# A change to a kernel

A Trainium2 kernel in raw Bass. Each change is traced through the code before it is run; then its result is given, and at the end why.

## The inputs

From the reference program:

~~~python
D_MODEL = 2048
BATCH = 1
SEQ = 256
DEPTH = 2
GRID_W = 64
CTX_LEN = 256
N_MIXERS = 2
N_HEADS = 16
N_KV_HEADS = 4
HEAD_DIM = D_MODEL // N_HEADS
KV_GROUP = N_HEADS // N_KV_HEADS
KV_DIM = N_KV_HEADS * HEAD_DIM
QKV_DIM = D_MODEL + 2 * KV_DIM
ROPE_THETA = 10000.0
Q_BLOCK = 128
N_FOURIER_GROUPS = 8
FOURIER_GROUP_DIM = D_MODEL // N_FOURIER_GROUPS
D_FF = 4 * D_MODEL
N_MOD = 6
EPS = 1e-6
N_ATTN_LAYERS = (DEPTH + N_MIXERS - 1) // N_MIXERS
N_FOURIER_LAYERS = DEPTH // N_MIXERS
kernel_name = "hybrid_gqa_fourier_dit_block"
_drawn_inputs = setup_inputs
def setup_inputs(seed: int = 0) -> dict:
    key = jax.random.key(seed)
    ks = jax.random.split(key, 16)
    f32 = jnp.float32
    def normal(k, shape, std):
        return jax.random.normal(k, shape, f32) * std
    return {
        "x": normal(ks[0], (BATCH, SEQ, D_MODEL), 1.0),
        "c": normal(ks[1], (BATCH, D_MODEL), 1.0),
        "ctx": normal(ks[2], (BATCH, CTX_LEN, D_MODEL), 1.0),
        "c_ctx": normal(ks[3], (D_MODEL,), 1.0),
        "ada_w": normal(ks[4], (DEPTH, D_MODEL, N_MOD * D_MODEL), 0.02),
        "ada_b": normal(ks[5], (DEPTH, N_MOD * D_MODEL), 0.05),
        "norm_mix_g": 1.0 + normal(ks[6], (DEPTH, D_MODEL), 0.02),
        "norm_mlp_g": 1.0 + normal(ks[7], (DEPTH, D_MODEL), 0.02),
        "attn_w_qkv": normal(ks[8], (N_ATTN_LAYERS, D_MODEL, QKV_DIM), D_MODEL ** -0.5),
        "attn_q_norm_g": 1.0 + normal(ks[9], (N_ATTN_LAYERS, HEAD_DIM), 0.02),
        "attn_k_norm_g": 1.0 + normal(ks[10], (N_ATTN_LAYERS, HEAD_DIM), 0.02),
        "attn_w_o": normal(ks[11], (N_ATTN_LAYERS, D_MODEL, D_MODEL), D_MODEL ** -0.5),
        "fourier_w_o": normal(ks[12], (N_FOURIER_LAYERS, D_MODEL, D_MODEL), D_MODEL ** -0.5),
        "mlp_w1": normal(ks[13], (DEPTH, D_MODEL, D_FF), D_MODEL ** -0.5),
        "mlp_w2": normal(ks[14], (DEPTH, D_FF, D_MODEL), D_FF ** -0.5),
        "final_norm_g": 1.0 + normal(ks[15], (D_MODEL,), 0.02),
    }
def setup_inputs(seed=0):
    import zlib
    import numpy as np
    out = dict(_drawn_inputs(seed))
    spreads = {}
    factors = {'norm_mix_g': 8.0,
     'norm_mlp_g': 2.786,
     'attn_q_norm_g': 8.0,
     'attn_k_norm_g': 8.0,
     'final_norm_g': 2.774}
    for name, (base, spread) in spreads.items():
        noise = np.random.default_rng([zlib.crc32(name.encode()), seed]).standard_normal(out[name].shape)
        drawn = base * np.exp(spread * noise) if base else spread * noise
        out[name] = __import__('jax').numpy.asarray(drawn.astype(out[name].dtype))
    for name, factor in factors.items():
        out[name] = (out[name] * factor).astype(out[name].dtype)
    return out
~~~

## The kernel

This version passes the check below. Parts that the changes do not touch are left out, as marked.

~~~python
from contextlib import ExitStack
import numpy as np
import concourse.bass as bass
from concourse import mybir
F32 = mybir.dt.float32
F32R = mybir.dt.float32r
ALU = mybir.AluOpType
ACT = mybir.ActivationFunctionType
AX_X = mybir.AxisListType.X
P = 128
D = 2048
KT = D // P
T = 256
HEADS, KV_HEADS, HD = 16, 4, 128
# ... lines 15 to 24 left out
LOOKAHEAD = 4
QKV = 48
# ... lines 27 to 35 stand in the diff
    if l == 0:
        return {(0, 44, 85)[j] + (12 * t) // 5: (v, t) for j, v in enumerate(UP_STEPS[0]) for t in range(KT)}
    return {6 * t: (9, t) for t in range(KT)}
# ... lines 39 to 43 left out
def column_block(p):
    return p % 6 if p < 18 else (4, 5, 0, 1, 2, 3)[p - 18]
# ... lines 46 to 63 stand in the diff
                fourier_w, w1, w2, final_g, ident_in, rope_in, dft_in, out):
    stack = ExitStack()
    base = [(nc.sbuf_base + 31) // 32 * 32]
    def place(name, shape, dt, at):
        return nc.alloc_sbuf_tensor_at(name, shape, dt, offset=at)
    def sb(name, shape, dt=F32):
        at = base[0]
# ... lines 71 to 73 left out
    hh_at = base[0]
    hh = sb("hh", [P, KT, 2, T], F32R)
    xT = place("xT", [P, KT, 2, T], F32, hh_at)[:, :, 1, :]
    h_hi, h_lo = hh[:, :, 0, :], hh[:, :, 1, :]
    shared = base[0]
    base[0] += 65536
    raw = sb("raw", [P, RAW, 2, NC])
# ... lines 81 to 86 stand in the diff
    ones = sb("ones", [P, P])
    bias_col = sb("bias_col", [P, 192])
    mod_col = sb("mod_col", [P, 192])
    modc_col = sb("modc_col", [P, 32])
    misc = sb("misc", [P, N_MISC])
    silu = sb("silu", [P, KT, 32])
    ada_rows = sb("ada_rows", [P, 2 * T])
# ... lines 94 to 98 left out
    q_rs = sb("q_rs", [P, HEADS, 2])
    a_col = sb("a_col", [P, 6, KT])
# ... lines 101 to 109 stand in the diff
    c_rows = place("c_rows", [P, 2, D], F32, shared + 32768)
    xn_in = place("xn_in", [P, 2, D], F32, shared + 49152)
    k_acc = place("k_acc", [P, 4, 512], F32, shared + 32768)
    v_acc = place("v_acc", [P, 4, 512], F32, shared + 40960)
# ... lines 114 to 123 left out
    kT = place("kT", [P, KV_HEADS, 2 * T], F32, shared)
    qT = place("qT", [P, HEADS, T], F32, shared + 8192)
# ... lines 126 to 141 left out
    y_rows = place("y_rows", [P, 2, D], F32, shared + 16384)
    hT = place("hT", [P, 4, 2, T], F32, shared + 36864)
    xn = place("xn", [P, 2, D], F32, shared + 49152)
    ps = stack.enter_context(nc.psum_tensor("ps", [P, 8, 512], F32))
# ... lines 146 to 152 stand in the diff
    ctx_rows_in = sem("ctx_rows_in")
    rope_in_sem = sem("rope_in_sem")
# ... lines 155 to 160 left out
    ada_mm = sem("ada_mm")
    rows_copied = sem("rows_copied")
    col_mm = sem("col_mm")
    prod_done = sem("prod_done")
    acc_out = sem("acc_out")
    acc_add = sem("acc_add")
# ... lines 167 to 171 left out
    x_T_out = sem("x_T_out")
    ctx_T = sem("ctx_T")
    ctx_T_out = sem("ctx_T_out")
# ... lines 175 to 179 left out
    epi_done = sem("epi_done")
    head_T = sem("head_T")
# ... lines 182 to 187 stand in the diff
    biased = sem("biased")
    hi_ready = sem("hi_ready")
    lo_ready = sem("lo_ready")
    slice_done = sem("slice_done")
    ada_used = sem("ada_used")
    mod_ready = sem("mod_ready")
# ... lines 194 to 204 left out
    score_ready = sem("score_ready")
    max_ready = sem("max_ready")
    exp_ready = sem("exp_ready")
    prob_ready = sem("prob_ready")
    probT_ready = sem("probT_ready")
    probT_out = sem("probT_out")
    pv_ready = sem("pv_ready")
    o_hi_ready = sem("o_hi_ready")
    o_ready = sem("o_ready")
    bank_full = sem("bank_full")
    gated_ready = sem("gated_ready")
    x_blk = sem("x_blk")
# ... lines 217 to 247 left out
    ada_v = [ada_w[l].rearrange("(t p) (m n) -> m t p n", p=P, n=D) for l in range(2)]
# ... lines 249 to 254 left out
    def _(sp):
        def load_piece(piece, src):
            if piece >= RAW:
                sp.wait_ge(lo_ready, 2 * (piece - RAW) + 2)
            sp.dma_start(raw[:, piece % RAW, :, :], src).then_inc(raw_in[piece % RAW], 16)
        def load_columns(piece, src):
            if piece >= RAW:
                sp.wait_ge(lo_ready, 2 * (piece - RAW) + 2)
# ... lines 263 to 272 stand in the diff
                sp.dma_start(gains[:, 0, :], q_g[0].partition_broadcast(P)).then_inc(rope_in_sem, 16)
                sp.dma_start(gains[:, 1, :], k_g[0].partition_broadcast(P)).then_inc(rope_in_sem, 16)
# ... lines 275 to 284 left out
            for k in range(FT):
                load_piece(P_DOWN[l] + k, w2_v[l][k])
# ... lines 287 to 311 stand in the diff
        def split_hi(s):
            piece = s // 2
# ... lines 314 to 316 left out
            elif s >= SPLIT:
                act.wait_ge(prod_done, products_before((s - SPLIT) // 2 + 1) if s < QKV + 2 else 64)
            act.activation(w_hi[:, s % SPLIT, :], raw[:, piece % RAW, s % 2, :], ACT.Copy).then_inc(hi_ready, 1)
        def accumulator(cb, tt):
            return (k_acc[:, tt, :], v_acc[:, tt, :])[cb - 4] if cb >= 4 else q_acc[:, tt, 512 * cb:512 * (cb + 1)]
        act.dma_start(vec_rows[0:16, 3, :], c[0].rearrange("(t p) -> t p", p=P)).then_inc(c_in, 16)
        act.dma_start(vec_rows[16:32, 3, :], c_ctx.rearrange("(t p) -> t p", p=P)).then_inc(c_in, 16)
        for tt in range(2):
            act.dma_start(x_tm[:, tt, :], x[0, tt * P:(tt + 1) * P, :]).then_inc(x_in, 16)
# ... lines 326 to 332 left out
        def square_in(st):
            if st < 2:
                act.wait_ge(x_in, 32)
            else:
                act.wait_ge(ctx_rows_in, 16)
            src = x_tm if st < 2 else c_rows
            for b in range(4):
                j = 4 * st + b
                if j >= 2:
                    act.wait_ge(xs_done, j - 1)
                act.activation(sq_in[:, j % 2, :], src[:, st % 2, 512 * b:512 * (b + 1)], ACT.Square,
                               accum_out=ss_in[:, j:j + 1]).then_inc(xs_done, 1)
        def root_in(st):
            act.wait_ge(xss_ready, st + 1)
            act.activation(rst_in[:, st, 1:2], rst_in[:, st, 0:1], ACT.Sqrt,
                           bias=eps_col[:, 1:2]).then_inc(xroot_ready, 1)
        for st in range(2):
            square_in(st)
            root_in(st)
        for i in range(8):
# ... lines 353 to 361 stand in the diff
                act.wait_ge(col_mm, g)
            act.activation(ada_rows[:, :], ps[:, 6 + g % 2, :], ACT.Copy).then_inc(rows_copied, 1)
        def shape(g, n):
            src, dst, shift = ((xT, h_hi, mod_col), (ctxT, hc_hi, modc_col))[n]
            act.wait_ge(a_ready, 2 * g + n + 1)
            if g == 0 and n == 1:
                act.wait_ge(ctx_T_out, 8)
            for kt in range(4 * g, 4 * g + 4):
                act.activation(src[:, kt, :], src[:, kt, :], ACT.Identity, bias=shift[:, kt:kt + 1],
                               scale=a_col[:, n, kt:kt + 1]).then_inc(mod_done, 1)
            act.wait_ge(mod_done, 4 * (2 * g + n + 1))
            act.activation(dst[:, 4 * g:4 * g + 4, :], src[:, 4 * g:4 * g + 4, :], ACT.Copy).then_inc(hhi_ready, 1)
        def first_copy(r):
            p, cb, tt = product_at(r)
            act.wait_ge(prod_done, r + 1)
# ... lines 377 to 390 left out
        def q_squares(b):
            for tt in range(2):
                act.wait_ge(acc_add, 56 + 2 * b + tt - 15)
# ... lines 394 to 398 left out
        def heads_out(i, bank):
            act.wait_ge(head_T, i + 1)
            src = ps[:, bank, :].rearrange("p (h t) -> p h t", h=4)
            if i < 4:
                dst = kT[:, :, i * P:(i + 1) * P]
            else:
                b, tt = (i - 4) // 2, i % 2
# ... lines 406 to 417 stand in the diff
                split_hi(2 * p + 2)
                split_hi(2 * p + 3)
            if g < 3 and i == 5:
# ... lines 421 to 427 left out
                shape(g + 1, 1)
                if g == 0:
                    first_copy(15)
# ... lines 431 to 436 stand in the diff
                heads_out(0, 6)
                heads_out(1, 7)
# ... lines 439 to 447 left out
        def row_out(i, blocks, bank0):
            for b in blocks:
                act.wait_ge(row_T, 4 * ROWS[i] + b + 1)
                act.activation(g_row[:, 512 * b:512 * (b + 1)], ps[:, bank0 + b, :], ACT.Copy).then_inc(row_ready, 1)
        for n in range(38):
            if n < 32:
# ... lines 454 to 457 left out
                act.activation(prob[:, n % 3, :], ps[:, 4 + n % 2, :], ACT.Exp, bias=nmax[:, n, 1:2],
                               scale=q_rs[:, h, tt:tt + 1], accum_out=nmax[:, n, 2:3]).then_inc(exp_ready, 1)
            m = n - 1
# ... lines 461 to 466 stand in the diff
                act.wait_ge(probT_ready, m + 1)
                if h >= 2:
# ... lines 469 to 480 stand in the diff
            if n >= 8 and n % 2 == 0:
                split_hi(52 + (n - 8) // 2)
# ... lines 483 to 492 stand in the diff
            if 8 * q + j >= 2:
# ... lines 494 to 496 left out
        def root_of(q, tt):
            act.wait_ge(ss_ready, 2 * q + tt + 1)
            act.activation(rstd[:, tt, 1:2], rstd[:, tt, 0:1], ACT.Sqrt, bias=eps_col[:, 2:3],
                           scale=1.0 / D).then_inc(root_ready, 1)
# ... lines 501 to 524 left out
        for l in range(2):
            if l == 1:
# ... lines 527 to 534 left out
                for g in range(9):
                    if g < 8:
                        for nt in range(2):
# ... lines 538 to 540 left out
                            act.activation(z_hi[:, g % 2, nt, :], ps[:, 2 * (g % 2) + nt, :], ACT.Copy).then_inc(zhi_ready, 1)
# ... lines 542 to 545 left out
                    if g >= 1:
                        act.wait_ge(y_mm, g)
                        act.activation(h_hi[:, 2 * g - 2:2 * g, :], ps[:, 4 + (g - 1) % 2, :].rearrange("p (a t) -> p a t", a=2),
                                       ACT.Copy, scale=1.0 / T).then_inc(yhi_ready, 1)
# ... lines 550 to 553 left out
            if l == 0:
                for k in range(12):
# ... lines 556 to 561 stand in the diff
            q = 2 * l
            stage_end(q, 2 * P_UP[l])
            first = 2 * P_UP[l]
            shift = mod_col[:, 96 * l + 48:96 * l + 64]
# ... lines 566 to 571 left out
            def b_half(blk):
# ... lines 573 to 575 left out
                act.activation(rows, ps[:, bank0:bank0 + 4, T:2 * T], ACT.Copy).then_inc(b_out, 1)
# ... lines 577 to 599 left out
            def u_hi(i):
# ... lines 601 to 604 left out
                slot = 2 * (i % 8)
# ... lines 606 to 615 left out
            for s in range(124):
# ... lines 617 to 621 left out
                if l == 0 and s == 44:
                    act.wait_ge(ulo_ready, 8)
                    act.dma_start(late_row[0:1, :], ada_b[1:2, 2 * D:3 * D]).then_inc(bias_in, 16)
# ... lines 625 to 628 left out
        for tt in range(2):
# ... lines 630 to 634 left out
    def _(dve):
        def split_lo(s):
            dve.wait_ge(hi_ready, s + 1)
# ... lines 638 to 648 stand in the diff
                    dve.wait_ge(col_T, COLS[before] + 1)
                if v == 1:
                    dve.wait_ge(head_T, 12)
                if v == 7:
                    dve.wait_ge(ulo_ready, 22)
            if n > 0:
                dve.wait_ge(ada_used, n)
            col = silu[:, t, 0:1]
            if t == 0:
                ins = nc.vector.tensor_scalar(sum_of(v)[:, :], ring(slot), col, None, ALU.mult)
            else:
                ins = nc.vector.scalar_tensor_tensor(sum_of(v)[:, :], ring(slot), col, sum_of(v)[:, :],
# ... lines 661 to 667 stand in the diff
            lay, m = SUMS[v]
            col = 96 * lay + 16 * m
            dve.wait_ge(col_T, COLS[v] + 1)
# ... lines 671 to 677 stand in the diff
        def step(ins):
# ... lines 679 to 683 left out
        nc.vector.memset(silu[:, :, :], 0.0).then_inc(silu_zero, 1)
        nc.vector.memset(ones[:, :], 1.0).then_inc(ones_set, 1)
        nc.vector.memset(eps_col[:, 0:1], EPS * HD).then_inc(eps_set, 1)
        nc.vector.memset(eps_col[:, 1:2], EPS * D).then_inc(eps_set, 1)
# ... lines 688 to 690 left out
        nc.vector.tensor_tensor(pick[:, :].rearrange("p (h v) -> p h v", h=2), corners[:, 0, :, 0:2], corners[:, 1, :, 0:2],
                                ALU.add).then_inc(pick_ready, 1)
# ... lines 693 to 701 left out
        def normed_in(st):
            src, dst = (x_tm, xn_in) if st < 2 else (c_rows, c_rows)
# ... lines 704 to 709 left out
        def take_mods(g):
            dve.wait_ge(col_mm, g + 1)
            if g == 0:
                dve.wait_ge(vec_ready, 3)
            cols = ps[:, 6 + g % 2, 0:16].rearrange("p (m f h v) -> p v m h f", f=2, m=2, h=2, v=2)
            for v, dst in enumerate((mod_col, modc_col)):
                for m in range(2):
                    at = slice(16 * m + 4 * g, 16 * m + 4 * g + 4)
                    nc.vector.tensor_tensor(dst[:, at].rearrange("p (h f) -> p h f", h=2), cols[:, v, m],
                                            bias_col[:, at].rearrange("p (h f) -> p h f", h=2), ALU.add).then_inc(start_mods, 1)
            dve.wait_ge(start_mods, 4 * g + 4)
            for v, dst in enumerate((mod_col, modc_col)):
                nc.vector.scalar_tensor_tensor(a_col[:, v, 4 * g:4 * g + 4], dst[:, 16 + 4 * g:20 + 4 * g], 1.0,
                                               misc[:, V_MIX + 4 * g:V_MIX + 4 * g + 4], ALU.add, ALU.mult).then_inc(a_ready, 1)
        def lower(g, n):
            src, hi, lo = ((xT, h_hi, h_lo), (ctxT, hc_hi, hc_lo))[n]
            kts = slice(4 * g, 4 * g + 4)
            dve.wait_ge(hhi_ready, 2 * g + n + 1)
            nc.vector.tensor_tensor(lo[:, kts, :], src[:, kts, :], hi[:, kts, :].bitcast(F32),
                                    ALU.subtract).then_inc(h_ready, 1)
# ... lines 730 to 733 left out
        def tables():
            dve.wait_ge(rope_in_sem, 48)
            for qk in range(2):
# ... lines 737 to 740 left out
                dst = tab[:, qk, 1].rearrange("p t (i e) -> p t i e", e=2)
# ... lines 742 to 745 left out
        def rotate(flat, qk, tt, slot):
            src = flat.rearrange("p (h d) -> p h d", h=4)
# ... lines 748 to 770 left out
        def q_epilogue(b, tt):
            if tt == 0:
                dve.wait_ge(q_root, b + 1)
                step(nc.vector.reciprocal(q_rs[:, 4 * b:4 * b + 4, :], q_rs[:, 4 * b:4 * b + 4, :]))
            if b or tt:
                dve.wait_ge(epi_done, 3 + 2 * b + tt)
            rotate(q_acc[:, tt, 512 * b:512 * (b + 1)], 0, tt, tt).then_inc(epi_done, 1)
# ... lines 778 to 780 left out
        normed_in(1)
# ... lines 782 to 813 stand in the diff
                    q_epilogue(0, 0)
# ... lines 815 to 818 left out
                if g < 3 and r % 16 == 13:
                    lower(g + 1, 0)
                if g < 3 and r % 16 == 15:
                    lower(g + 1, 1)
        split_lo(46)
# ... lines 824 to 830 stand in the diff
            if n < 32:
                h, tt = n // 2, n % 2
                dve.wait_ge(score_ready, n + 1)
# ... lines 834 to 836 left out
            m = n - 1
# ... lines 838 to 861 stand in the diff
            cols = slice(512 * nb, 512 * (nb + 1))
# ... lines 863 to 872 left out
            nc.vector.tensor_tensor(gated[:, j % 2, :], ps[:, bank, :], g_row[:, cols], ALU.mult).then_inc(gated_ready, 1)
            dve.wait_ge(gated_ready, 8 * q + j + 1)
            nc.vector.tensor_tensor(x_tm[:, tt, cols], x_tm[:, tt, cols], gated[:, j % 2, :], ALU.add).then_inc(x_blk, 1)
# ... lines 876 to 914 left out
        for l in range(2):
            if l == 1:
# ... lines 917 to 937 left out
                split_lo(2 * P_WO[1] + 3)
            first = 2 * P_WO[l]
            v = 2 if l == 0 else 8
# ... lines 941 to 951 stand in the diff
                        ada_step(v, s // 2)
                    split_lo(first + s + LOOKAHEAD)
                ada_step(v, 14)
# ... lines 955 to 961 stand in the diff
                    gain_tm(2, V_MLP + KT, 160, 8)
# ... lines 963 to 970 left out
            def add_halves(blk):
# ... lines 972 to 974 left out
                nc.vector.tensor_tensor(rows, ps[:, bank0:bank0 + 4, 0:T], rows, ALU.add).then_inc(ab_ready, 1)
# ... lines 976 to 993 left out
            def u_lo(i):
                slot = 2 * (i % 8)
# ... lines 996 to 1017 left out
        for tt in range(2):
# ... lines 1019 to 1023 left out
    def _(pe):
        mm = nc.tensor.matmul
# ... lines 1026 to 1029 left out
        def tile_out(bank0, j):
            return ps[:, bank0 + j // 2, (j % 2) * T:(j % 2 + 1) * T]
        def product(r):
# ... lines 1033 to 1039 stand in the diff
                pe.wait_ge(acc_add, r - 21)
            hi, lo = (h_hi, h_lo) if tt < 2 else (hc_hi, hc_lo)
# ... lines 1042 to 1046 left out
                ins = three(ps[:, r % 6, :], hi[:, kt, tok], lo[:, kt, tok], w_hi[:, sl % SPLIT, w], w_lo[:, sl % SPLIT, w],
                            k == 0, k == 3)
# ... lines 1049 to 1056 stand in the diff
            m, q = q // 4, q % 4
            for k in range(4):
                for h in range(2):
                    j = 32 * (2 * (k % 2) + h)
                    ins = mm(ps[j:j + 32, 6 + g % 2, m * T:(m + 1) * T], silu[:, 4 * q + k, :], w[:, k, h, :],
                             start=(q == 0 and k < 2), stop=(q == 3 and k >= 2), skip_group_check=True)
            ins.then_inc(ada_mm, 1)
        def ada_cols(g):
# ... lines 1065 to 1070 stand in the diff
            if i < 4:
                src = k_acc[:, i, :]
            else:
                b, tt = (i - 4) // 2, i % 2
                src = q_acc[:, tt, 512 * b:512 * (b + 1)]
            for h in range(4):
                ins = nc.tensor.transpose(ps[:, bank, h * P:(h + 1) * P], src[:, h * HD:(h + 1) * HD], ident[:, :])
            ins.then_inc(head_T, 1)
        def wo_half(half, k, tt):
            sl = QKV + 16 * half + k
            if tt == 0:
                pe.wait_ge(lo_ready, sl + 1)
                if half == 0:
                    pe.wait_ge(o_ready, k + 1)
            tok = slice(tt * P, (tt + 1) * P)
            for nb in range(2):
                w = slice(512 * nb, 512 * (nb + 1))
                ins = three(ps[:, 4 * half + 2 * tt + nb, :], h_hi[:, k, tok], h_lo[:, k, tok], w_hi[:, sl % SPLIT, w],
                            w_lo[:, sl % SPLIT, w], k == 0, k == KT - 1)
                if k == KT - 1 and (tt == 0 or nb == 0):
                    ins.then_inc(bank_full, 1)
            if tt == 1:
                ins.then_inc(slice_done, 1)
        def wo_last():
            for tt in range(2):
                tok = slice(tt * P, (tt + 1) * P)
                for nb in range(2):
                    w = slice(512 * nb, 512 * (nb + 1))
                    for k in (KT - 2, KT - 1):
                        sl = QKV + 16 + k
                        pe.wait_ge(lo_ready, sl + 1)
                        dst = ps[:, 4 + 2 * tt + nb, :]
# ... lines 1103 to 1105 left out
                        mm(dst, h_hi[:, k, tok], w_lo[:, sl % SPLIT, w], start=False, stop=False, skip_group_check=True)
                        ins = mm(dst, h_lo[:, k, tok], w_hi[:, sl % SPLIT, w], start=False, stop=(k == KT - 1), skip_group_check=True)
                    if tt == 0 or nb == 0:
# ... lines 1109 to 1115 stand in the diff
        def turn_row(v, blocks, bank0):
            pe.wait_ge(biased, ROWS[v] + 1)
            for b in blocks:
                mm(ps[:, bank0 + b, :], ones[:, :], sum_of(v)[:, 512 * b:512 * (b + 1)], start=True, stop=True).then_inc(row_T, 1)
        def bank_of(tt, nb):
            return ps[:, 4 * (1 - tt) + nb, :]
        def rows_bank(s, k, tt, nb, start, stop, frees=0):
# ... lines 1123 to 1144 left out
        def turn_x(q, tt, i, bank, wait_bank=None):
# ... lines 1146 to 1151 left out
        def up_slice(l, blk, p):
            s = 2 * P_UP[l] + 8 * blk + p
            pe.wait_ge(lo_ready, s + 1)
            for a in range(2):
                k = 2 * p + a
                for j in range(4):
                    bank = 4 * (blk % 2) + j
                    w = slice(512 * a + P * j, 512 * a + P * (j + 1))
                    mm(ps[:, bank, :].rearrange("p (a t) -> p a t", a=2), w_hi[:, s % SPLIT, w], hh[:, k, :, :], start=(k == 0), stop=False,
                       skip_group_check=True)
                    ins = mm(ps[:, bank, 0:T], w_lo[:, s % SPLIT, w], h_hi[:, k, :], start=False, stop=(k == KT - 1),
                             skip_group_check=True)
# ... lines 1164 to 1170 left out
        for i in range(8):
            pe.wait_ge(xn_made, 3 + i // 4)
            if i >= 4:
                pe.wait_ge(x_T_out, i - 3)
# ... lines 1175 to 1181 left out
        for i, n in enumerate((96, 96, 64)):
            nc.tensor.transpose(ps[:, 7, i * P:i * P + n], vec_rows[0:n, i, :], ident[0:n, 0:n]).then_inc(vec_T, 1)
        for n in range(4, 8):
# ... lines 1185 to 1204 stand in the diff
                    pe.wait_ge(vec_ready, 3)
                ada_piece(8 * (g + 1) + ADA_AFTER.index(j))
# ... lines 1207 to 1212 left out
            if r == 58:
                pe.wait_ge(head_T_out, 1)
                turn_heads(2, 6)
                pe.wait_ge(head_T_out, 2)
                turn_heads(3, 7)
        pe.wait_ge(head_T_out, 3)
# ... lines 1219 to 1253 stand in the diff
            if n >= 4 and n % 2 == 0 and n < 36:
                h = (n - 4) // 2
# ... lines 1256 to 1276 stand in the diff
                def stage1(g):
                    pe.wait_ge(hl_ready, 8 + g + 1)
# ... lines 1279 to 1286 left out
                def stage2(g):
                    pe.wait_ge(z_ready, 2 * g + 2)
                    if g == 0:
                        pe.wait_ge(row_ready, 4 * ROWS[6] + 2)
# ... lines 1291 to 1313 left out
                pe.wait_ge(x_blk, 8 + 8)
# ... lines 1315 to 1322 left out
                turn_row(6, range(2, 4), 4)
            if l == 0:
                pe.wait_ge(row_ready, 4)
# ... lines 1326 to 1332 stand in the diff
                pe.wait_ge(y_ready, 8)
                pe.wait_ge(row_ready, 4 * ROWS[6] + 4)
                for k in range(KT - 2):
# ... lines 1336 to 1338 left out
            def turn_pair(i):
                if i >= 4:
                    pe.wait_ge(hT_ready, 2 * (8 * q + i - 4) + 2)
                for tt in range(2):
# ... lines 1343 to 1354 stand in the diff
                if blk == 1:
# ... lines 1356 to 1384 left out
def constants():
    ident = np.eye(P, dtype=np.float32)
# ... lines 1387 to 1418 left out
~~~

## The check

Each version is built for the chip and then run in the instruction-level simulator with its race detector on. The run must end, and the outputs must be finite and agree with the reference within bounds. A version can fail by a data race, a semaphore race, a deadlock, NaN or inf, wrong values, a read of memory that it has not written, or a refusal by the build. The simulator fills memory that was never written with NaN and refuses most reads of bytes that still belong to an earlier tile.

## Change 1, to the kernel above

~~~diff
--- before.py
+++ after.py
@@ -27,9 +27,9 @@
 P_WO = (24, 168)
 P_UP = (40, 184)
 P_DOWN = (104, 248)
-SUMS = [(0, 3), (0, 2), (0, 4), (1, 0), (0, 5), (1, 1), (1, 2), (1, 3), (1, 4), (1, 5)]
-ROWS = {1: 0, 4: 1, 6: 2, 9: 3}
-COLS = {0: 0, 2: 1, 3: 2, 5: 3, 7: 4, 8: 5}
+SUMS = [(0, 2), (0, 3), (0, 4), (1, 0), (0, 5), (1, 1), (1, 2), (1, 3), (1, 4), (1, 5)]
+ROWS = {0: 0, 4: 1, 6: 2, 9: 3}
+COLS = {1: 0, 3: 1, 5: 2, 7: 3, 8: 4}
 UP_STEPS = {0: (3, 4, 5), 1: (9,)}
 ADA_AFTER = (1, 2, 4, 5, 7, 8, 10, 11)
 def step_slices(l):
@@ -46,18 +46,20 @@
 def product_at(r):
     p = max(p for p in range(24) if products_before(p) <= r)
     return p, column_block(p), r - products_before(p)
-def start_entry(n):
-    return n
-def vector_entry(i):
-    return 32 + i
 def start_slot(n):
-    return start_entry(n) % 3, start_entry(n) // 3 + 1
+    return n if n < 7 else (n - 7) % 3
 def vector_slot(i):
-    if i < 16:
-        return vector_entry(i) % 3, vector_entry(i) // 3 + 1
-    return i % 2, 17 + (i - 16) // 2
-STARTS = {start_entry(n): n for n in range(32)}
-VECTORS = {vector_entry(i): i for i in range(16)}
+    if i < 8:
+        return (7, 3)[i % 2]
+    if 32 <= i < 48:
+        return (8, 0, 1, 4, 5)[(i - 32) % 5]
+    return i % 2
+def start_count(n):
+    return sum(start_slot(m) == start_slot(n) for m in range(n + 1))
+def vector_count(i):
+    return sum(start_slot(m) == vector_slot(i) for m in range(32)) + sum(vector_slot(m) == vector_slot(i) for m in range(i + 1))
+def summed_before(i):
+    return i if i < 32 else i - 16
 V_C, V_CC, V_MIX, V_MLP = 0, 16, 32, 64
 N_MISC = 96
 def layer_block(nc, x, c, ctx_in, c_ctx, ada_w, ada_b, norm_mix_g, norm_mlp_g, w_qkv, q_g, k_g, w_o,
@@ -81,6 +83,7 @@
     w_hi = sb("w_hi", [P, SPLIT, NC], F32R)
     w_lo = sb("w_lo", [P, SPLIT, NC], F32R)
     ada_raw = sb("ada_raw", [P, 2, D])
+    ada_sum_at = base[0]
     ada_sum = sb("ada_sum", [P, D])
     g_row = sb("g_row", [P, D])
     ident = sb("ident", [P, P])
@@ -101,9 +104,13 @@
     eps_col = sb("eps_col", [P, 3])
     assert base[0] <= nc.sbuf_usable_end, base[0]
     def ring(slot):
-        return ada_raw[:, slot, :] if slot < 2 else g_row[:, :]
-    vec_rows = place("vec_rows", [P, 4, P], F32, shared)
-    sq_in = place("sq_in", [P, 2, 512], F32, shared + 8192)
+        if slot < 3:
+            return ada_raw[:, slot, :] if slot < 2 else g_row[:, :]
+        return spare[slot - 3][:, :]
+    vec_rows = place("vec_rows", [P, 4, P], F32, ada_sum_at + 4096)
+    sq_in = place("sq_in", [P, 2, 512], F32, ada_sum_at)
+    spare = [place(f"spare{i}", [P, D], F32, at) for i, at in enumerate(
+        (shared, shared + 8192, shared + 16384, shared + 24576, hh_at, shared + 49152))]
     hc = place("hc", [P, KT, 2, T], F32R, shared)
     ctxT = place("ctxT", [P, KT, 2, T], F32, shared)[:, :, 1, :]
     hc_hi, hc_lo = hc[:, :, 0, :], hc[:, :, 1, :]
@@ -146,7 +153,7 @@
     def sem(name):
         return stack.enter_context(nc.semaphore(name))
     raw_in = [sem(f"raw_in{i}") for i in range(RAW)]
-    ada_in = [sem(f"ada_in{i}") for i in range(3)]
+    ada_in = [sem(f"ada_in{i}") for i in range(9)]
     c_in = sem("c_in")
     small_in = sem("small_in")
     x_in = sem("x_in")
@@ -182,6 +189,7 @@
     head_T_out = sem("head_T_out")
     inv_ready = sem("inv_ready")
     col_T = sem("col_T")
+    scale_ready = sem("scale_ready")
     row_T = sem("row_T")
     row_ready = sem("row_ready")
     bias_in = sem("bias_in")
@@ -263,10 +271,11 @@
             dst = raw[:, piece % RAW, :, :].rearrange("p h (k n) -> p (h k) n", k=2)
             sp.dma_start(dst, src).then_inc(raw_in[piece % RAW], 16)
         sp.dma_start(ident[:, :], ident_in).then_inc(c_in, 16)
-        sp.wait_ge(x_in, 32)
-        sp.dma_start(c_rows[:, :, :], ctx_in[0].rearrange("(a p) d -> p a d", p=P)).then_inc(ctx_rows_in, 16)
+        sp.wait_ge(ada_mm, 5)
         for p in range(24):
             load_columns(p, wqkv_v[p // 6, column_block(p)])
+            if p == 0:
+                sp.dma_start(c_rows[:, :, :], ctx_in[0].rearrange("(a p) d -> p a d", p=P)).then_inc(ctx_rows_in, 16)
             if p == 14:
                 sp.wait_ge(prod_done, 32)
                 sp.dma_start(rope[:, :, :, :], rope_in.rearrange("a (t p) d -> p a t d", p=P)).then_inc(rope_in_sem, 16)
@@ -287,25 +296,46 @@
         sp.wait_ge(out_done, 16 * 8)
     @block.gpsimd
     def _(pool):
-        def load(entry, slot, src):
-            if entry >= 3:
-                if entry - 3 in STARTS:
-                    pool.wait_ge(ada_mm, STARTS[entry - 3] + 1)
-                else:
-                    pool.wait_ge(ada_used, VECTORS[entry - 3] + 1)
-            pool.dma_start(ring(slot) if len(src.shape) == 2 else ring(slot).rearrange("p (k c) -> p k c", k=4), src).then_inc(ada_in[slot], 16)
         def load_start(n):
-            load(start_entry(n), start_slot(n)[0], start_v[n // 8, n % 8 // 4, n % 4])
+            if n >= 10:
+                pool.wait_ge(ada_mm, n - 2)
+            elif n >= 7:
+                pool.wait_ge(ada_mm, n - 6)
+            dst = ring(start_slot(n)).rearrange("p (k c) -> p k c", k=4)
+            pool.dma_start(dst, start_v[n // 8, n % 8 // 4, n % 4]).then_inc(ada_in[start_slot(n)], 16)
         def load_vector(i):
             lay, m = SUMS[i // KT]
-            if i < 16:
-                load(vector_entry(i), vector_slot(i)[0], ada_v[lay][m, i % KT])
+            if i < 2:
+                pool.wait_ge(prod_done, 16)
+            elif i == 8:
+                pool.wait_ge(ada_mm, 32)
+            elif i == 9:
+                pool.wait_ge(ada_mm, 30)
+            elif i < 32:
+                pool.wait_ge(ada_used, i - 1)
+            elif i == 32:
+                pool.wait_ge(head_T, 12)
+            elif i < 35:
+                pool.wait_ge(ada_used, i - 2)
+            elif i < 37:
+                pool.wait_ge(score_ready, 32)
+            elif i < 48:
+                pool.wait_ge(ada_mm, i - 4)
+            elif i < 50:
+                pool.wait_ge(ada_mm, i - 4)
             else:
-                pool.wait_ge(ada_used, i - 2 if i < 18 else i - 1)
-                pool.dma_start(ring(i % 2), ada_v[lay][m, i % KT]).then_inc(ada_in[i % 2], 16)
-        for n in range(32):
+                pool.wait_ge(ada_used, i - 17)
+            pool.dma_start(ring(vector_slot(i)), ada_v[lay][m, i % KT]).then_inc(ada_in[vector_slot(i)], 16)
+        for n in range(19):
             load_start(n)
-        for i in range(160):
+        load_vector(0)
+        load_vector(1)
+        for a in range(6):
+            load_start(19 + 2 * a)
+            load_start(20 + 2 * a)
+            load_vector(2 + a)
+        load_start(31)
+        for i in range(8, 160):
             load_vector(i)
     @block.scalar
     def _(act):
@@ -353,9 +383,6 @@
             act.wait_ge(x_T, i + 1)
             act.activation(xT[:, 2 * i:2 * i + 2, :], ps[:, i % 4, :].rearrange("p (a t) -> p a t", a=2),
                            ACT.Copy).then_inc(x_T_out, 1)
-        for st in range(2, 4):
-            square_in(st)
-            root_in(st)
         def rows_out(g):
             act.wait_ge(ada_mm, 8 * g + 8)
             if g:
@@ -406,12 +433,14 @@
                 dst = qT[:, 4 * b:4 * b + 4, tt * P:(tt + 1) * P]
             act.activation(dst, src, ACT.Copy).then_inc(head_T_out, 1)
         rows_out(0)
+        shape(0, 0)
         split_hi(0)
         split_hi(1)
-        shape(0, 0)
+        for st in range(2, 4):
+            square_in(st)
+            root_in(st)
         split_hi(2)
         split_hi(3)
-        shape(0, 1)
         for p in range(22):
             g, i = p // 6, p % 6
             if p:
@@ -431,6 +460,8 @@
             elif g == 0:
                 for r in range(products_before(p), products_before(p + 1)):
                     first_copy(r)
+                if p == 1:
+                    shape(0, 1)
             if p == 19:
                 k_squares()
             if p == 20:
@@ -461,6 +492,10 @@
             if 0 <= m < 32:
                 act.wait_ge(inv_ready, m + 1)
                 act.activation(prob[:, m % 3, :], prob[:, m % 3, :], ACT.Copy, scale=nmax[:, m, 3:4]).then_inc(prob_ready, 1)
+            if n >= 5 and n % 2 == 1 and n < 37:
+                h = (n - 5) // 2
+                act.wait_ge(pv_ready, h + 1)
+                act.activation(h_hi[:, h, :], ps[:, 7, 0:T], ACT.Copy).then_inc(o_hi_ready, 1)
             m = n - 2
             if 0 <= m < 32:
                 h, tt = m // 2, m % 2
@@ -469,12 +504,8 @@
                     act.wait_ge(pv_ready, h - 1)
                 act.activation(probT[:, h % 2, :, tt * P:(tt + 1) * P],
                                ps[:, 6, :].rearrange("p (s q) -> p s q", s=4), ACT.Copy).then_inc(probT_out, 1)
-            if n in (3, 4, 6, 7, 9, 10):
-                heads_out(6 + (3, 4, 6, 7, 9, 10).index(n), 6)
-            if n >= 5 and n % 2 == 1 and n < 37:
-                h = (n - 5) // 2
-                act.wait_ge(pv_ready, h + 1)
-                act.activation(h_hi[:, h, :], ps[:, 7, 0:T], ACT.Copy).then_inc(o_hi_ready, 1)
+            if n in (1, 3, 5, 7, 9, 11):
+                heads_out(6 + n // 2, 7)
             if n in (1, 3):
                 split_hi(47 + n)
                 split_hi(48 + n)
@@ -483,10 +514,10 @@
             if n in (2, 4):
                 q_squares(1 + n // 2)
             if n == 20:
-                act.wait_ge(ada_used, 16)
+                act.wait_ge(ada_mm, 32)
                 act.dma_start(g_row[0:1, :], ada_b[0:1, 2 * D:3 * D]).then_inc(bias_in, 16)
         split_hi(67)
-        row_out(1, range(4), 4)
+        row_out(0, range(4), 4)
         def square_bank(q, j):
             tt, nb, bank = bank_at(q, j)
             act.wait_ge(x_blk, 8 * q + j + 1)
@@ -556,6 +587,8 @@
                     split_hi(first + 16 + k + LOOKAHEAD)
                     if 2 <= k < 6:
                         square_bank(0, k - 2)
+                act.wait_ge(ada_mm, 48)
+                act.activation(ada_rows[:, :], ps[:, 0, :], ACT.Copy).then_inc(rows_copied, 1)
             else:
                 for s in range(28):
                     split_hi(first + s + LOOKAHEAD)
@@ -638,11 +671,12 @@
             nc.vector.tensor_tensor(w_lo[:, s % SPLIT, :], raw[:, s // 2 % RAW, s % 2, :],
                                     w_hi[:, s % SPLIT, :].bitcast(F32), ALU.subtract).then_inc(lo_ready, 1)
         def ada_step(v, t):
-            n = KT * v + t
-            slot, count = vector_slot(n)
-            dve.wait_ge(ada_in[slot], 16 * count)
+            i = KT * v + t
+            n = summed_before(i)
+            slot = vector_slot(i)
+            dve.wait_ge(ada_in[slot], 16 * vector_count(i))
             if t == 0:
-                before = {2: 0, 3: 2, 4: 3, 5: 4, 6: 5, 8: 6, 9: 8}.get(v)
+                before = {3: 0, 4: 3, 5: 4, 6: 5, 8: 6, 9: 8}.get(v)
                 if before in ROWS:
                     dve.wait_ge(row_T, 4 * ROWS[before] + 4)
                 if before in COLS:
@@ -661,7 +695,7 @@
                                                      ALU.mult, ALU.add)
             ins.then_inc(ada_used, 1)
         def add_bias(v, row):
-            dve.wait_ge(ada_used, KT * v + KT)
+            dve.wait_ge(ada_used, summed_before(KT * v) + KT)
             dve.wait_ge(bias_in, 16 * (ROWS[v] + 1))
             nc.vector.tensor_tensor(sum_of(v)[0:1, :], sum_of(v)[0:1, :], row[0:1, :], ALU.add).then_inc(biased, 1)
         def take_col(v, bank):
@@ -671,7 +705,10 @@
             nc.vector.tensor_tensor(mod_col[:, col:col + 16], ps[:, bank, 0:16], bias_col[:, col:col + 16],
                                     ALU.add).then_inc(mod_ready, 1)
         def gain_tm(q, g0, col, v):
-            dve.wait_ge(mod_ready, COLS[v] + 1)
+            if v in COLS:
+                dve.wait_ge(mod_ready, COLS[v] + 1)
+            else:
+                dve.wait_ge(scale_ready, 1)
             nc.vector.scalar_tensor_tensor(a_col[:, q + 2, :], mod_col[:, col:col + 16], 1.0, misc[:, g0:g0 + KT], ALU.add,
                                            ALU.mult).then_inc(a_ready, 1)
         steps = [0]
@@ -782,32 +819,34 @@
         for i, (dst, w) in enumerate(((bias_col[:, 0:96], 96), (bias_col[:, 96:192], 96), (misc[:, 32:96], 64))):
             dve.wait_ge(vec_T, 3)
             nc.vector.tensor_copy(dst, ps[:, 7, i * P:i * P + w]).then_inc(vec_ready, 1)
+        take_mods(0)
+        split_lo(0)
+        split_lo(1)
+        lower(0, 0)
         total_in(2)
         normed_in(2)
         total_in(3)
         normed_in(3)
-        take_mods(0)
-        split_lo(0)
-        split_lo(1)
-        lower(0, 0)
         split_lo(2)
         split_lo(3)
-        for i in range(8):
-            dve.wait_ge(ctx_T, i + 1)
-            nc.vector.tensor_copy(ctxT[:, 2 * i:2 * i + 2, :],
-                                  ps[:, i % 4, :].rearrange("p (a t) -> p a t", a=2)).then_inc(ctx_T_out, 1)
-        lower(0, 1)
         for p in range(22):
             g, i = p // 6, p % 6
             if p:
                 split_lo(2 * p + 2)
                 split_lo(2 * p + 3)
-            if p == 18:
+            if p == 2:
+                for i in range(8):
+                    dve.wait_ge(ctx_T, i + 1)
+                    nc.vector.tensor_copy(ctxT[:, 2 * i:2 * i + 2, :],
+                                          ps[:, 4 + i % 2, :].rearrange("p (a t) -> p a t", a=2)).then_inc(ctx_T_out, 1)
+                lower(0, 1)
+            if p == 17:
                 tables()
-            if p >= 18:
-                for t in ((0, 1, 2), (3, 4), (5, 6), (7, 8))[p - 18]:
-                    ada_step(0, t)
+            if p in (18, 20):
+                ada_step(0, 8 + (p - 18) // 2)
             for r in range(products_before(p), products_before(p + 1)):
+                if g in (1, 2) and r % 16 in (4, 7, 10, 13):
+                    ada_step(0, 4 * (g - 1) + (r % 16 - 4) // 3)
                 if p == 19:
                     k_epilogue(r - 52)
                 if p == 21 and r == 59:
@@ -824,7 +863,7 @@
         split_lo(47)
         q_epilogue(0, 1)
         add_product(60)
-        taken = 9
+        taken = 10
         for n in range(38):
             if 1 <= n <= 3:
                 add_product(60 + n)
@@ -838,24 +877,22 @@
             if 0 <= m < 32:
                 dve.wait_ge(exp_ready, m + 1)
                 nc.vector.reciprocal(nmax[:, m, 3:4], nmax[:, m, 2:3]).then_inc(inv_ready, 1)
+            if n in (2, 4):
+                split_lo(46 + n)
+                split_lo(47 + n)
+            if n >= 9 and n % 2 == 1:
+                split_lo(52 + (n - 9) // 2)
+            if n in (0, 2, 4, 6, 8, 10):
+                q_epilogue(1 + n // 4, n // 2 % 2)
             if n >= 5 and n % 2 == 1 and n < 37:
                 h = (n - 5) // 2
                 dve.wait_ge(o_hi_ready, h + 1)
                 nc.vector.tensor_tensor(h_lo[:, h, :], ps[:, 7, 0:T], h_hi[:, h, :].bitcast(F32), ALU.subtract).then_inc(o_ready, 1)
-            if n in (1, 3):
-                split_lo(47 + n)
-                split_lo(48 + n)
-            if n >= 8 and n % 2 == 0:
-                split_lo(52 + (n - 8) // 2)
-            if n in (0, 1, 3, 4, 6, 7):
-                q_epilogue(*{0: (1, 0), 1: (1, 1), 3: (2, 0), 4: (2, 1), 6: (3, 0), 7: (3, 1)}[n])
-            if n == 14:
-                take_col(0, 7)
-            while taken < 32 and taken - 9 < 23 * (n + 1) // 34:
+            while taken < 32 and taken - 10 < (n - 3) * 22 // 31 and (taken < 16 or n >= 12):
                 ada_step(taken // 16, taken % 16)
                 taken += 1
-            if n == 35:
-                add_bias(1, g_row)
+            if n == 30:
+                add_bias(0, g_row)
         split_lo(67)
         def gate_bank(q, j):
             tt, nb, bank = bank_at(q, j)
@@ -941,11 +978,10 @@
             if l == 0:
                 for k in range(12):
                     split_lo(first + 16 + k + LOOKAHEAD)
-                    ada_step(v, k)
                     if 1 <= k < 5:
                         gate_bank(0, k - 1)
-                for t in range(12, 16):
-                    ada_step(v, t)
+                    if k == 8:
+                        take_col(1, 1)
             else:
                 for s in range(28):
                     if s % 2 == 0:
@@ -955,7 +991,13 @@
                 ada_step(v, 15)
             q = 2 * l
             def scales():
-                take_col(v, 0 if l == 0 else 7)
+                if l == 0:
+                    dve.wait_ge(col_mm, 5)
+                    nc.vector.tensor_tensor(mod_col[:, 64:80].rearrange("p (j f) -> p j f", j=4),
+                                            ps[:, 0, 0:16].rearrange("p (f j) -> p j f", j=4),
+                                            bias_col[:, 64:80].rearrange("p (j f) -> p j f", j=4), ALU.add).then_inc(scale_ready, 1)
+                else:
+                    take_col(v, 7)
                 if l == 0:
                     gain_tm(0, V_MLP, 64, 2)
                 else:
@@ -1033,7 +1075,9 @@
             p, cb, tt = product_at(r)
             g = p // 6
             if r < 4:
-                pe.wait_ge(ctx_T_out, 5 + r)
+                pe.wait_ge(x_T_out, 8)
+            elif r < 6:
+                pe.wait_ge(ctx_T_out, 3 + r)
             elif 6 <= r < 22:
                 pe.wait_ge(acc_out, r - 5)
             elif r >= 22:
@@ -1049,8 +1093,8 @@
             ins.then_inc(prod_done, 1)
         def ada_piece(n):
             g, q = n // 8, n % 8
-            slot, count = start_slot(n)
-            pe.wait_ge(ada_in[slot], 16 * count)
+            slot = start_slot(n)
+            pe.wait_ge(ada_in[slot], 16 * start_count(n))
             if g >= 2 and q == 0:
                 pe.wait_ge(start_mods, 4 * (g - 2) + 4)
             w = ring(slot).rearrange("p (k h c) -> p k h c", k=4, h=2)
@@ -1065,6 +1109,19 @@
             pe.wait_ge(rows_copied, g + 1)
             for f in range(4):
                 ins = mm(ps[:, 6 + g % 2, 4 * f:4 * f + 4], ada_rows[:, f * P:(f + 1) * P], pick[:, :], start=True, stop=True)
+            ins.then_inc(col_mm, 1)
+        def scale_piece(t):
+            slot = vector_slot(32 + t)
+            pe.wait_ge(ada_in[slot], 16 * vector_count(32 + t))
+            for j in range(4):
+                ins = mm(ps[32 * j:32 * j + 32, 0, :], silu[:, t, :], ring(slot)[:, 512 * j:512 * (j + 1)], start=(t == 0),
+                         stop=(t == KT - 1), skip_group_check=True)
+            ins.then_inc(ada_mm, 1)
+        def scale_cols():
+            pe.wait_ge(rows_copied, 5)
+            heads = ident[:, :].rearrange("p (j r) -> p j r", r=32)[:, :, 0]
+            for f in range(4):
+                ins = mm(ps[:, 0, 4 * f:4 * f + 4], ada_rows[:, f * P:(f + 1) * P], heads, start=True, stop=True)
             ins.then_inc(col_mm, 1)
         def turn_heads(i, bank):
             pe.wait_ge(epi_done, i + 1)
@@ -1109,7 +1166,7 @@
                         ins.then_inc(bank_full, 1)
             ins.then_inc(slice_done, 1)
         def turn_col(v, bank):
-            pe.wait_ge(ada_used, KT * (v + 1))
+            pe.wait_ge(ada_used, summed_before(KT * v) + KT)
             for f in range(KT):
                 ins = mm(ps[:, bank, f:f + 1], sum_of(v)[:, f * P:(f + 1) * P], ones[:, 0:1], start=True, stop=True)
             ins.then_inc(col_T, 1)
@@ -1185,20 +1242,21 @@
             ada_piece(n)
         pe.wait_ge(pick_ready, 1)
         ada_cols(0)
-        for i in range(8):
+        def turn_ctx(i):
             pe.wait_ge(xn_made, 7 + i // 4)
-            if i < 4:
-                pe.wait_ge(x_T_out, i + 5)
-            else:
-                pe.wait_ge(ctx_T_out, i - 3)
+            if i >= 2:
+                pe.wait_ge(ctx_T_out, i - 1)
             for k in range(2):
                 for tt in range(2):
                     f = 2 * i + k
-                    ins = nc.tensor.transpose(ps[:, i % 4, k * T + tt * P:k * T + (tt + 1) * P], c_rows[:, tt, f * P:(f + 1) * P],
+                    ins = nc.tensor.transpose(ps[:, 4 + i % 2, k * T + tt * P:k * T + (tt + 1) * P], c_rows[:, tt, f * P:(f + 1) * P],
                                               ident[:, :])
             ins.then_inc(ctx_T, 1)
         for r in range(61):
             product(r)
+            if r == 3:
+                for i in range(8):
+                    turn_ctx(i)
             g, j = r // 16, r % 16
             if g < 3 and j in ADA_AFTER:
                 if g == 0 and j == ADA_AFTER[0]:
@@ -1219,35 +1277,37 @@
         turn_heads(4, 6)
         pe.wait_ge(head_T_out, 4)
         turn_heads(5, 7)
+        def score(n):
+            h, tt = n // 2, n % 2
+            if n % 8 == 0:
+                pe.wait_ge(head_T_out, 6 + n // 4)
+            if n < 2:
+                pe.wait_ge(acc_add, 43 + n)
+            else:
+                pe.wait_ge(exp_ready, n - 1)
+            mm(ps[:, 4 + n % 2, :], qT[:, h, tt * P:(tt + 1) * P], kT[:, h // 4, :], start=True, stop=True).then_inc(score_ready, 1)
+        score(0)
         for n in range(38):
-            if n < 32:
-                h, tt = n // 2, n % 2
-                if n % 8 == 0:
-                    pe.wait_ge(head_T_out, 6 + n // 4)
-                if n < 2:
-                    pe.wait_ge(acc_add, 43 + n)
-                else:
-                    pe.wait_ge(exp_ready, n - 1)
-                mm(ps[:, 4 + n % 2, :], qT[:, h, tt * P:(tt + 1) * P], kT[:, h // 4, :], start=True, stop=True).then_inc(score_ready, 1)
+            if n + 1 < 32:
+                score(n + 1)
             if n < 3:
                 product(61 + n)
             if n == 36:
                 pe.wait_ge(exp_ready, 32)
-                turn_row(1, range(2), 4)
+                turn_row(0, range(2), 4)
                 pe.wait_ge(probT_out, 32)
-                turn_row(1, range(2, 3), 4)
+                turn_row(0, range(2, 3), 4)
             if n >= 6:
-                k, half = (n - 6) // 2, n % 2
                 if n == 6:
                     pe.wait_ge(acc_add, 48)
-                wo_half(0, k, half)
-            m = n - 2
+                wo_half(0, (n - 6) // 2, n % 2)
+            m = n - 1
             if 0 <= m < 32:
                 pe.wait_ge(prob_ready, m + 1)
                 if m >= 1:
                     pe.wait_ge(probT_out, m)
-                if m in (0, 2, 3, 5, 6, 8, 9):
-                    pe.wait_ge(head_T_out, {0: 5, 2: 7, 3: 8, 5: 9, 6: 10, 8: 11, 9: 12}[m])
+                else:
+                    pe.wait_ge(head_T_out, 5)
                 for st in range(4):
                     ins = nc.tensor.transpose(ps[:, 6, st * P:(st + 1) * P], prob[:, m % 3, st * P:(st + 1) * P], ident[:, :])
                 ins.then_inc(probT_ready, 1)
@@ -1256,21 +1316,18 @@
                 pe.wait_ge(probT_out, 2 * h + 2)
                 if h:
                     pe.wait_ge(o_ready, h)
-                else:
-                    pe.wait_ge(head_T_out, 6)
-                if n == 14:
-                    pe.wait_ge(mod_ready, 1)
+                if n <= 12:
+                    pe.wait_ge(head_T_out, 6 + n // 2)
                 for st in range(4):
                     ins = mm(ps[:, 7, 0:T], v_acc[:, st, (h // 4) * HD:(h // 4 + 1) * HD], probT[:, h % 2, st, :], start=(st == 0),
                              stop=(st == 3))
                 ins.then_inc(pv_ready, 1)
-            if n == 13:
-                pe.wait_ge(o_ready, 5)
-                turn_col(0, 7)
-            if n in (3, 4, 6, 7, 9, 10):
-                pe.wait_ge(probT_out, n - 1)
-                turn_heads(6 + (3, 4, 6, 7, 9, 10).index(n), 6)
-        turn_row(1, range(3, 4), 4)
+            if n in (1, 3, 5, 7, 9, 11):
+                pe.wait_ge(head_T_out, 6 if n == 1 else 6 + n // 2)
+                if n >= 5:
+                    pe.wait_ge(o_ready, (n - 3) // 2)
+                turn_heads(6 + n // 2, 7)
+        turn_row(0, range(3, 4), 4)
         for l in range(2):
             q = 2 * l
             if l == 1:
@@ -1326,7 +1383,16 @@
                 for k in range(KT - 2):
                     for tt in range(2):
                         wo_half(1, k, tt)
+                    if k == 2:
+                        pe.wait_ge(x_blk, 1)
+                    if k >= 2:
+                        for t in range((k - 2) * KT // 12, (k - 1) * KT // 12):
+                            scale_piece(t)
+                    if k == 8:
+                        pe.wait_ge(x_blk, 2)
+                        turn_col(1, 1)
                 wo_last()
+                scale_cols()
             else:
                 first = 2 * P_WO[l]
                 pe.wait_ge(z_ready, 16)
@@ -1343,12 +1409,16 @@
                     turn_x(q, tt, i, 4 + i % 4)
             v = 2 if l == 0 else 8
             pe.wait_ge(x_blk, 8 * q + 4)
-            turn_col(v, 0 if l == 0 else 7)
             if l == 0:
                 pe.wait_ge(x_blk, 8)
+            else:
+                turn_col(v, 7)
             for i in range(3):
                 turn_pair(i)
-            pe.wait_ge(mod_ready, COLS[v] + 1)
+            if l == 0:
+                pe.wait_ge(scale_ready, 1)
+            else:
+                pe.wait_ge(mod_ready, COLS[v] + 1)
             turn_pair(3)
             pe.wait_ge(x_blk, 8 * q + 8)
             for blk in range(16):
~~~

### Trace

**1. Hunks in order.**
- `SUMS`, `ROWS`, `COLS`: sums 0 and 1 swap; modulation 2 becomes a row, 3 a column, sum 2 leaves `COLS`.
- Slot helpers: nine ring slots, with `start_count`, `vector_count`, `summed_before`.
- SBUF: `vec_rows`, `sq_in` move into `ada_sum`; six `spare` places over `shared` and `hh_at`.
- Semaphores: `ada_in` has nine entries; `scale_ready` is new.
- SP: `c_rows` load goes after piece 0; first wait is `ada_mm` 5.
- Pool: new load order and waits.
- ACT: context squares later; `shape(0, 1)` moves into the `p == 1` trip; attention order, `h_hi`, `heads_out` on bank 7; extra `ada_rows` copy.
- DVE: context copies and `lower(0, 1)` move into `p == 2`; vector steps respaced; `scales()` reads bank 0.
- PE: first products wait on other counts; `turn_ctx` after product 3 on banks 4 and 5; `scale_piece`, `scale_cols`; scores one trip ahead.

**2. Are the start loads safe?** Pieces 0 to 6 take slots 0 to 6, bytes `shared` to `shared + 32768` for slots 3 to 6. Piece 7 takes slot 0 after `ada_mm` 1, piece 10 slot 0 after `ada_mm` 8, piece 31 slot 0 after `ada_mm` 29, which covers piece 28. Each wait covers the previous tenant. `ctxT` later overwrites slots 3 to 6, but only after `ctx_T`, raised on PE behind pieces 0 to 7; the Trainium skill's TensorE page says matmuls complete in program order. Closed.

**3. Does `ada_sum` hold its new tenants?** `sq_in` is 2*512*4 = 4096 bytes at offset 0, `vec_rows` 4*128*4 = 2048 at 4096; `ada_sum` has 8192. The first printed `ada_step(0, 0)` stands at r = 20, after the vector-row transposes. They fit.

**4. Vector loads.** Vector 0 enters slot 7 (first 8192 bytes of `hh`, kt 0 to 3) and vector 1 slot 3 (same kt of `hc`) after `prod_done` 16, the end of group 0. Vector 2 waits `ada_used` 1, vector 8 `ada_mm` 32 (piece 31), vector 9 `ada_mm` 30 (piece 29). Vector 37 reuses slot 8 after `ada_mm` 33, vector 48 slot 0 after `ada_mm` 44 (vector 43), vector 50 after `ada_used` 33 (vector 48). Counts hold. Whether `sum_of(1)` shares `shared + 49152` with slot 8 stands in lines left out.

**5. Can the Pool queue stall PE?** Vector 2 sits between starts 20 and 21 and needs `ada_used` 1, raised by DVE at r = 20. PE needs piece 21 only after r = 24. Start 31 follows vector 7, which needs `ada_used` 6 at r = 39; piece 31 is due after r = 43. No cycle there.

**6. PSUM banks at the start.** `turn_ctx(i)` uses banks 4 and 5; i = 2 waits `ctx_T_out` 1, i = 7 waits 6. Product 4 (bank 4) waits `ctx_T_out` 7 and product 5 (bank 5) waits 8. Products 0 to 3 use banks 0 to 3 after `x_T_out` 8. No bank is shared unordered here.

**7. Who feeds the moved context copies, and who waits on them?** ACT emits `split_hi(0)` to `split_hi(3)` before the loop, so `hi_ready` stands at 4. Trip p = 0 emits none (`if p:`). Trip p = 1 emits `split_hi(2 * p + 2)` and `split_hi(2 * p + 3)`, slices 4 and 5: `hi_ready` reaches 6. Then g = 0, i = 1 enters the `elif g == 0` branch: `first_copy(2)`, `first_copy(3)`, then `if p == 1: shape(0, 1)`. Inside, `if g == 0 and n == 1: act.wait_ge(ctx_T_out, 8)`. ACT stops there until all eight copies exist. Slices 6 and 7 belong to ACT's trip p = 2, behind that wait.

**8. What does DVE do before the copies?** `split_lo(0)` to `split_lo(3)` precede its loop; p = 1 runs `split_lo(4)` and `split_lo(5)`, served by `hi_ready` 5 and 6. Trip p = 2 begins with `if p:` and `split_lo(2 * p + 2)`, that is `split_lo(6)`, whose first line is `dve.wait_ge(hi_ready, s + 1)`, so 7. Only after `split_lo(6)` and `split_lo(7)` comes `if p == 2:` with the eight copies carrying `.then_inc(ctx_T_out, 1)`.

**9. Is there another way out of that cycle?** The printed producer of `hi_ready` is the `w_hi` copy in `split_hi`; no printed line raises it a seventh time before `shape(0, 1)`. `ctx_T_out` is raised by the DVE copies alone, since the older copy loop before `lower(0, 1)` is removed. The lines left out of the ACT loop ahead of the `elif g == 0` branch sit inside `if g < 3 and i == 5`, which first holds at p = 5. The Trainium skill's PSUM page calls the ScalarE and VectorE queues strict FIFO, so neither engine skips its blocked wait. ACT waits for `ctx_T_out` 8, DVE waits for `hi_ready` 7, each held behind the other. PE stops as well, in `turn_ctx(2)` at `ctx_T_out` 1. This does not close: nothing advances.

**10. Could the earlier order have avoided it by counts?** Before the change the eight copies preceded the DVE loop and needed only `hi_ready` up to 4, with `shape(0, 1)` after `split_hi(3)`. In the new code the wait precedes slice 6 on ACT while the supply follows slice 6 on DVE. The mismatch is one trip and independent of timing.

**11. Remaining places, briefly.** `scale_piece` writes four 32-partition quadrants of bank 0, with `start` at t = 0 in each; the PSUM page treats quadrants as independent zero regions. The t ranges run from 0 at k = 2 to 14 and 15 at k = 13, so `ada_mm` ends at 48. `scale_cols` picks rows 0, 32, 64 and 96, giving `ps[:, 0, 4 * f + j]`, and the DVE rearrange matches features 4j + f. `taken` starts at 10, reaches 16 at n = 12 and 32 at n = 34; `add_bias(0, g_row)` at n = 30 is served by ACT's DMA at n = 20. `bank_at` and `gated` are left out. None of this is reached if step 9 stands.

**12. Weighing.** The cycle between `shape(0, 1)` and `split_lo(6)` is certain on every schedule and lies in the first group of products. The traced accesses ahead of it show no race. The unseen placement of `sum_of(1)` could only matter later. The forecast is a deadlock, with ACT at `ctx_T_out`, DVE at `hi_ready` and PE at `ctx_T_out`.

Verdict before the run: it deadlocks (chance of passing: 3 in 100).

### Result

The version deadlocked.

~~~text
DeadlockException: Deadlock detected!
simulate(): machine quiescent with 30 timeline(s) still parked — deadlock:
  core 0 I-1231: parked on SemWait { wait: SyncWait { sync_type: semaphore, id: 136, ant_name: Some("ctx_T_out"), wait_mode: sem_ge_imm, wait_value: Some(8), wait_reg: None }, receive_overhead_ns: 8 }
  core 0 I-132: parked on SemWait { wait: SyncWait { sync_type: semaphore, id: 153, ant_name: Some("lo_ready"), wait_mode: sem_ge_imm, wait_value: Some(8), wait_reg: None }, receive_overhead_ns: 0 }
  core 0 I-4308: parked on SemWait { wait: SyncWait { sync_type: semaphore, id: 152, ant_name: Some("hi_ready"), wait_mode: sem_ge_imm, wait_value: Some(7), wait_reg: None }, receive_overhead_ns: 7 }
[cut]
~~~

## Trying a fix

Steps 7 to 9 already found this fault. I-1231 at `ctx_T_out` 8 is ACT in `shape(0, 1)`; I-4308 at `hi_ready` 7 is DVE in `split_lo(6)`. I-132 at `lo_ready` 8 is a follower, likely SP's reload; the message is cut before the rest.

~~~diff
--- before.py
+++ after.py
@@ -835,5 +835,5 @@
                 split_lo(2 * p + 2)
                 split_lo(2 * p + 3)
-            if p == 2:
+            if p == 1:
                 for i in range(8):
                     dve.wait_ge(ctx_T, i + 1)
~~~

In trip 1 DVE needs only `hi_ready` 6 before the copies, and ACT raises that before `shape(0, 1)`. PE reaches `turn_ctx` with `lo_ready` 4, so all eight copies can run, then `lower(0, 1)`. No count, bank or byte range changes. The main risk is a fault that the deadlock hid: the unseen place of `sum_of(1)` beside slot 8, left-out waits, or the reordered attention loop. Its printed counts close, so passing is somewhat likelier than not. Chance of passing: 66 in 100.

The patched version passed the check.

The pass confirms that DVE can make the eight copies once `split_lo(5)` is done; the patched version was not run on a chip. This cures the fault. The copies and `lower(0, 1)` now precede `split_lo(6)` and `split_lo(7)`, and the patch gives up only their place in trip 2. Another place to mend is ACT's `if p == 1:` before `shape(0, 1)`, moved to trip 2. The reading of I-132 as SP fits whatever the left-out value of `RAW` is: the load of piece `RAW + 3` waits for `lo_ready` 8, and DVE has raised it only to 6.

## Why change 1 failed

The deciding rule is the code's wait order together with the strict FIFO ScalarE and VectorE queues of the Trainium skill's PSUM page: neither engine passes its blocked wait. Before the change the copies stood ahead of the DVE loop, needing no slice past 3, so ACT's wait always had its supply. A chip would hang too.

The trace in hindsight. The verdict before the run was right, and steps 7 to 9 decided it. One detail of step 1 is false: modulation 2 was already a row and modulation 3 already a column before the change, and only their sum indices swap. It does not bear on the verdict. The claim of step 9 that PE stops in `turn_ctx(2)` is not visible in the cut message.

Step 4's doubt about where `sum_of(1)` lies rested on left-out lines, and the first run ended too early to settle it. The patched version keeps that placement and met no simulator fault. Step 3 also assumes that `ada_sum` is what `ada_step(0, 0)` writes, though `sum_of` is left out.

To carry over. When a block is moved into an engine's software-pipelined loop, compare, for each in-order engine, the wait inside the moved block with the waits queued ahead of its producer. Here a wait in trip 1 on ACT needed DVE work queued behind a slice that ACT issues only in trip 2.
